# A change to a kernel

A Trainium2 kernel in raw Bass. Each change is traced through the code before it is run; then its result is given, and at the end why.

## The inputs

From the reference program:

~~~python
D_MODEL = 1024
BATCH = 1
SEQ = 512
DEPTH = 1
MEM_LEN = 256
EPS = 1e-6
S5_WIDTH = 512
S5_GROUP = 16
S5_GROUPS = S5_WIDTH // S5_GROUP
S5_STATE = 64
SGU_WIDTH = 1024
SGU_HEADS = 8
SGU_HEAD_DIM = SGU_WIDTH // SGU_HEADS
CHUNK = 128
XATTN_HEADS = 4
XATTN_HEAD_DIM = D_MODEL // XATTN_HEADS
D_FF = ((8 * D_MODEL // 3 + 255) // 256) * 256
OFF_U = S5_WIDTH
OFF_V = OFF_U + SGU_WIDTH
OFF_GA = OFF_V + SGU_WIDTH
OFF_GB = OFF_GA + D_MODEL
IN_COLS = OFF_GB + D_MODEL
DEPTH_2 = 2
HEAD_DIM = 64
BLOCK = 128
ROPE_THETA = 10000.0
FOX_HEADS = 8
DSA_HEADS = 8
IDX_HEADS = 4
IDX_DIM = 64
DSA_TOPK_MAX = 256
RET_HEADS = 8
SWA_Q_HEADS = 8
SWA_KV_HEADS = 2
SWA_WINDOW = 128
N_BRANCH = 4
BRANCH_WIDTH = 8 * HEAD_DIM
D_FF_2 = 2816
CONV_WIDTH = 3
N_IN = sum(COL_SIZES)
_drawn_inputs = setup_inputs
def setup_inputs(seed=0):
    out = dict(first_inputs(seed))
    for name, value in second_inputs(seed + 1).items():
        if name != "x":
            out[name + "_2"] = value
    return out
def setup_inputs(seed=0):
    import zlib
    import numpy as np
    out = dict(_drawn_inputs(seed))
    spreads = {}
    factors = {'s5_lam_re': 64.0,
     'sgu_ln_g': 6.073,
     'sgu_ln_b': 6.312,
     'sgu_bias': 3.577,
     'xattn_norm_g': 8.0,
     'mem_norm_g': 6.455,
     'forget_bias_2': 31.544,
     'ret_norm_2': 5.306,
     'attn_sinks_2': 59.47,
     'conv_b_2': 4.88,
     'final_norm_2': 7.737,
     'ffn_norm_g': 6.608,
     'ffn_norm_2': 3.678}
    for name, (base, spread) in spreads.items():
        noise = np.random.default_rng([zlib.crc32(name.encode()), seed]).standard_normal(out[name].shape)
        drawn = base * np.exp(spread * noise) if base else spread * noise
        out[name] = __import__('jax').numpy.asarray(drawn.astype(out[name].dtype))
    for name, factor in factors.items():
        out[name] = (out[name] * factor).astype(out[name].dtype)
    return out
~~~

## The kernel

This version passes the check below. Parts that the changes do not touch are left out, as marked.

~~~python
from contextlib import ExitStack
import numpy as np
import concourse.bass as bass
from concourse import mybir
ALU = mybir.AluOpType
ACT = mybir.ActivationFunctionType
F32 = mybir.dt.float32
F32R = mybir.dt.float32r
AXX = mybir.AxisListType.X
P = 128
T = 512
NB = T // P
D = 1024
KD = D // P
# ... lines 15 to 19 left out
H = 8
HD = 64
# ... lines 22 to 37 left out
MF, MW, MVB, MVD, MIX2 = 0, 8, 12, 76, 204
SLOTS = 8
ARENA = 27776
SPLITS = 4
# ... lines 42 to 55 left out
PRIMED = 1
class Ring:
    def __init__(self):
        self.slot, self.split, self.before, self.landed, self.units = {}, {}, {}, {}, {}
        self.room, self.split_room = {}, {}
        at = before = 0
        pieces, owner, split_owner = [0] * SLOTS, [0] * SLOTS, [0] * SPLITS
        stages = [("a", 0, pad_units(FIRST))] + [("b", l, pad_units(LAYER)) for l in range(LAYERS)]
        for stage, l, parts in stages:
            for part in parts:
                reps, body = (part[1], part[2]) if part[0] == "loop" else (1, part)
# ... lines 67 to 94 left out
              "xo0", "xo1", "ss_ff", (5, ["upa", "upb"]), "upc", "dn0", "dn1", "ss_fin"]
JOBS_LAYER = ["vecs", "ss_at", "mix1", "mix2", "ix1", "ix2", "ix3", "qB", "qA", "kA", "lf", "vA",
              "ft", "fb0", "fb1", "tA", "tB", "qC", "kC", "vC", "qD", "gC", "tC", "tD",
# ... lines 98 to 103 stand in the diff
        seq, count = 0, [0, 0]
        for stage, l, jobs in [("a", 0, JOBS_FIRST)] + [("b", l, JOBS_LAYER) for l in range(LAYERS)] + [
                ("c", 0, JOBS_LAST)]:
            for job in jobs:
                reps, body = job if isinstance(job, tuple) else (1, [job])
                for i in range(reps):
# ... lines 110 to 115 left out
    def nth(self, name, l=0, i=0):
        v = self.before[(name, 0, 0)]
        for reg, other in ((l, (1, 0)), (i, (0, 1))):
            if (name,) + other in self.before:
                v = v + reg * (self.before[(name,) + other] - self.before[(name, 0, 0)])
        return v
# ... lines 122 to 160 left out
W_AT, W_FF, W_RET, W_CB, W_C2, W_C0, W_C1 = 0, 8, 16, 20, 64, 108, 152
W_ROWS1, W_ROWS2 = 108, 88
def two_blocks(nc, I, out):
    ring, jobs = Ring(), Jobs()
    ds = bass.ds
    with ExitStack() as ctx:
        def sb(name, *shape):
            return ctx.enter_context(nc.sbuf_tensor(name, [P, *shape], F32))
# ... lines 169 to 172 left out
        S = Signals()
# ... lines 174 to 176 left out
        drained = [S["half0_drained"], S["half1_drained"]]
        ps = [ctx.enter_context(nc.psum_tensor(f"half{h}", [P, 4 * T], F32)) for h in range(2)]
# ... lines 179 to 185 left out
        C, at = {}, 0
# ... lines 187 to 191 left out
        vec = sb("vec", W_ROWS1 + W_ROWS2)
        vec0 = sb("vec0", V_ROWS)
        rms = sb("rms", T)
        qz = sb("qz", 2, T)
# ... lines 196 to 198 left out
        with nc.sbuf_tensor("arena", [P, ARENA], F32) as arena:
# ... lines 200 to 209 left out
        def banks(h, n=4, w=T):
            return ps[h][:, 0:n * T].rearrange("p (a b) -> p a b", b=T)[:, :, 0:w]
# ... lines 212 to 243 left out
        Q, K, V = A(0, NB, T), A(2048, NB, T), A(4096, NB, T)
        qB, gC, qD = A(6144, NB, T), K, Q
        mix1, mix2 = A(8192, NB, T), A(10240, NB, MIX2)
        kBB, kII, kDD = A(11056, T), A(11568, T), A(4096, 2, T)
        selb = A(12080, 1280)
        logit = A(13360, 2, 1280)
        probT = A(15920, 1280)
        fb, part = A(17200, H, T), A(17200, NB, T)
        otm = A(21296, NB, T)
        yAH, yAL, yBH, yBL = R(23344, NB, T), R(25392, NB, T), R(6144, NB, T), R(11056, NB, T)
        yCH, yCL, yDH, yDL = R(19248, NB, T), R(2048, NB, T), R(0, NB, T), R(4096, NB, T)
# ... lines 255 to 265 left out
        causal = [(0, 0, 128, 896, 0), (1, 0, 256, 1024, 128), (2, 0, 384, 512, 384), (3, 0, 512, 0, 768)]
        window = [(0, 0, 128, 896, 0), (1, 0, 256, 1024, 128), (2, 128, 256, 512, 384), (3, 256, 256, 0, 640)]
        forward = [(0, 512, 0, 0), (1, 384, 512, 512), (2, 256, 1024, 896), (3, 128, 896, 1152)]
        def turned_blocks(blocks):
            return [(j, b, k0, at) for j in range(NB) for b, k0, n, _, at in blocks if k0 <= j * P < k0 + n]
        def nth_head(br, l):
            return l * (4 * H) + ("fox", "dsa", "ret", "swa").index(br) * H
        def nth_soft(br, l):
            return l * (3 * H) + ("fox", "dsa", "swa").index(br) * H
        def done(eng, name, l=0, i=0):
            eng.wait_ge(weights_used, ring.at(ring.before, name, ring.units[name] - 1, l, i) + 1)
        def plain(eng):
# ... lines 278 to 284 stand in the diff
                    assert ring.at(table, name, u, 0, reps) == ring.at(table, after, u, 0, 0)
        def lin(w, r0, c0):
            return lambda u: [(slice(0, 512), w[ds(r0 + u * P, P), ds(c0, 512)])]
        block = ctx.enter_context(nc.Block())
        @block.sync
        def _(sp):
            sp.dma_start(x_in, I["x"].rearrange("(b p) d -> p b d", p=P)).then_inc(S["x_loaded"], 16)
            def load(name, pieces, l=0, i=0):
                for u in range(ring.units[name]):
# ... lines 294 to 298 left out
                    for cols, src in pieces(u):
                        sp.dma_start(slot[:, s, cols], src).then_inc(landed[s], 16)
# ... lines 301 to 327 left out
            with sp.Fori(0, LAYERS) as l:
                r = l * D
                sp.wait_ge(S["vecs_turned"], 1)
                sp.wait_ge(S["merged_b"], PRIMED + l * 6)
                seen = S["layer_vecs_loaded"]
                for at, n, key in ((W_AT, 8, "attn_norm_2"), (W_FF, 8, "ffn_norm_2"), (W_RET, 4, "ret_norm_2"), (W_CB, 44, "conv_b_2")):
                    sp.dma_start(vrow[at:at + n, 0, :], I[key][ds(l, 1), :].rearrange("o (r p) -> (o r) p", p=P)).then_inc(seen, 16)
                taps = I["conv_w_2"]
                sp.dma_start(vrow[W_C2:W_C2 + 44, 0, :], taps[ds(l * 3 + 2, 1), :].rearrange("o (r p) -> (o r) p", p=P)).then_inc(seen, 16)
                sp.dma_start(vrow[0:88, 1, :], taps[ds(l * 3, 2), :].rearrange("o (r p) -> (o r) p", p=P)).then_inc(seen, 16)
                sp.dma_start(sink[:, :], I["attn_sinks_2"][ds(l, 1), :].to_broadcast([P, H])).then_inc(seen, 16)
                sp.dma_start(fbias[0:H, :], I["forget_bias_2"][ds(l, 1), :].rearrange("o h -> h o")).then_inc(seen, 16)
                def cols(*pieces):
# ... lines 341 to 374 left out
        def _(pe):
            def fill(name, l=0, i=0):
                h, n = jobs.half[name], jobs.nth(name, l, i)
                if not isinstance(n, int) or n > 0:
                    pe.wait_ge(drained[h], n)
                return ps[h]
            def linear(name, act, l=0, i=0, n=T, tokens=None, cols=512, ready=None):
                o = fill(name, l, i)
                last = ring.units[name] - 1
                for k in range(last + 1):
# ... lines 385 to 388 left out
                    high, rest = act(k)
# ... lines 390 to 422 left out
            pe.sem_inc(S["s5_out"], PRIMED)
# ... lines 424 to 463 left out
            with pe.Fori(0, 2) as c:
# ... lines 465 to 475 left out
                def out_of_states(t):
                    e, d, j = t // 8, t % 8 // 4, t % 4
                    pe.wait_ge(S["s5_back_dve"], c * 16 + t + 1)
                    pe.wait_ge(S["s5_back_pool"], PRIMED + c * 16 + t + 1)
                    if t % 8 == 0:
                        pe.wait_ge(S["s5_y_read"], PRIMED + c * 2)
# ... lines 482 to 494 left out
            pe.wait_ge(S["s5_y_read"], PRIMED + 4)
# ... lines 496 to 578 left out
            with pe.Fori(0, LAYERS) as l:
# ... lines 580 to 587 left out
                pe.wait_ge(S["roped"], PRIMED + l * 5 + 1)
# ... lines 589 to 607 left out
                for b in range(NB):
                    if b == 0:
                        plain(pe)
# ... lines 611 to 613 left out
                for g in range(2):
                    o = fill(f"bfb{g}", l)
                    for h in range(4):
                        for n, part_of_sum in enumerate((fFH, fFL)):
# ... lines 618 to 632 stand in the diff
                    def head(i, p, last):
# ... lines 634 to 640 stand in the diff
                            scores(i + 1, p)
                        pe.wait_ge(S["heads_turned_read"], nth_soft(br, l) + h + 1)
                        pe.wait_ge(S["heads_out_read"], PRIMED + nth_head(br, l) + h)
# ... lines 644 to 654 stand in the diff
                    head(3, 0, True)
                    head(3, 1, True)
                    pe.wait_ge(S["heads_out_read"], PRIMED + nth_head(br, l) + H)
                def turn_out(name):
                    o = fill(name, l)
                    for c in range(NB):
                        for b in range(NB):
# ... lines 662 to 671 stand in the diff
                linear("bvC", stream, l, tokens=NB)
                for name in ("bqD", "bgC"):
                    pe.wait_ge(drained[jobs.half[name]], jobs.nth(name, l))
                pe.wait_ge(S["roped"], PRIMED + l * 5 + 4)
                read_out(pe, "bvC", l)
                def ret_scores(i, p):
                    h = i * 2 + p
                    pe.wait_ge(S["heads_staged"], nth_head("ret", l) + h + 1)
                    pe.wait_ge(S["heads_scores_read"], PRIMED + nth_head("ret", l) + h)
                    for j, n, at, _ in forward:
                        mm = pe.matmul(ps[0][:, at:at + n], qz[:, p, j * P:j * P + P],
                                       Q[:, ds(i, 1), j * P:T].rearrange("p a b -> p (a b)"), start=True, stop=True)
                    mm.then_inc(S["heads_scores"], 1)
                def ret_out(i, p):
                    h = i * 2 + p
                    pe.wait_ge(S["heads_scores_read"], PRIMED + nth_head("ret", l) + h + 1)
                    pe.wait_ge(S["heads_out_read"], PRIMED + nth_head("ret", l) + h)
                    for b in range(NB):
                        for j in range(b + 1):
                            at = forward[j][3] + (b - j) * P
                            mm = pe.matmul(ps[1][:, 3 * T + b * HD:3 * T + b * HD + HD], logit[:, p, at:at + P],
                                           V[:, j, ds(i * P + p * HD, HD)], start=(j == 0), stop=(j == b))
# ... lines 694 to 700 left out
                ret_scores(3, 1)
                ret_out(3, 0)
                ret_out(3, 1)
# ... lines 704 to 714 stand in the diff
                        linear(f"bgt{n}", stream, l, c)
                        if n == 2:
                            pe.wait_ge(S["yc_split"], l + 1)
                        linear(f"bbr{n}", split(high, rest), l, c)
                linear("bwo0", halves(merged_bH, merged_bL), l, ready=lambda k: (S[f"merged_b_split{k // 4}"], l + 1))
                linear("bwo1", halves(merged_bH, merged_bL), l)
                square_sum("bss_ff", l)
                with pe.Fori(0, 5) as i:
                    linear("bupa", stream, l, i, ready=normed("bss_ff", l))
# ... lines 724 to 736 left out
        def _(act):
# ... lines 738 to 748 left out
            def evac(dst, src, h, func=ACT.Copy, **kw):
                act.activation(dst, src, func, **kw).then_inc(drained[h], 1)
            def round_units(name, l, i, units, cols):
                for u in units:
                    s, p = ring.slot[(name, u)], ring.split[(name, u)]
                    act.wait_ge(landed[s], ring.at(ring.landed, name, u, l, i))
                    free = ring.at(ring.before, name, u, l, i) + ring.split_room[(name, u)]
                    if not isinstance(free, int) or free > 0:
                        act.wait_ge(weights_used, free)
                    act.activation(wH[:, p, 0:cols], slot[:, s, 0:cols], ACT.Copy).then_inc(weights_high, 1)
            def ahead(name, l=0, i=0, cols=512):
                round_units(name, l, i, range(SPLITS), cols)
            def others(name, l=0, i=0, cols=512):
                round_units(name, l, i, range(SPLITS, ring.units[name]), cols)
            def square_first(name, src):
                act.activation(squares(name), src, ACT.Square).then_inc(S["squared_first"], 1)
# ... lines 765 to 774 left out
            def round_norm(name, l=0):
                for k in range(KD):
                    act.wait_ge(S["normed_chunk"], split_chunks(name, l) + k + 1)
                    act.activation(nH[:, k, :], squares(name)[:, k, :], ACT.Copy).then_inc(S["normed_high"], 1)
# ... lines 779 to 798 left out
            R = [row[0:32, n, :] for n in range(24)]
# ... lines 800 to 806 left out
            act.activation(R[13], R[11], ACT.Sin, bias=half_pi[0:32, :], scale=-TWO_PI).then_inc(S["s5_circle"], 1)
# ... lines 808 to 829 left out
            with act.Fori(0, 2) as c:
                act.wait_ge(S["s5_out"], PRIMED + c * 16)
# ... lines 832 to 837 left out
                def turns(t):
# ... lines 839 to 841 left out
                    act.activation(whole[:, t % 2, :], rms[:, :], ACT.Identity, scale=rate, bias=rounder).then_inc(S["s5_turns"], 1)
                turns(0)
                turns(1)
                for t in range(16):
# ... lines 846 to 848 left out
                    if t >= 3:
                        act.wait_ge(S["s5_back_dve"], c * 16 + t - 2)
                        act.wait_ge(S["s5_back_pool"], PRIMED + c * 16 + t - 2)
# ... lines 852 to 858 left out
            act.wait_ge(S["s5_y_read"], PRIMED + 4)
            act.activation(uT, uT, ACT.Gelu_apprx_tanh).then_inc(S["s5_gelu"], 1)
            act.wait_ge(S["s5_gelu"], 1)
            act.activation(yH, uT, ACT.Copy).then_inc(S["ya_high"], 1)
# ... lines 863 to 867 left out
            act.activation(yH, uT, ACT.Copy).then_inc(S["ya_high"], 1)
# ... lines 869 to 884 left out
            act.activation(mH, mT, ACT.Copy).then_inc(S["mem_high"], 1)
# ... lines 886 to 890 left out
            with act.Fori(0, 2) as c:
# ... lines 892 to 894 left out
                for n, (key, then) in enumerate((("ga", "gb"), ("gb", None))):
                    done(act, "a" + key, 0, c)
                    act.wait_ge(drained[jobs.half["apa"]], jobs.nth("apa", 0, c) + (n - 1))
# ... lines 898 to 904 left out
            def round_merged(c, ready, merged, high, signal):
                act.wait_ge(*ready)
                act.activation(high[c], merged[:, 4 * c:4 * c + 4, :], ACT.Copy).then_inc(signal, 1)
# ... lines 908 to 942 left out
            def x_exp(h):
                act.wait_ge(S["x_max"], h + 1)
                p, half = h % 2, jobs.half[f"axs{h}"]
                for b in range(NB):
                    ins = act.activation(xp[:, p, b, :], ps[half][:, b * M:b * M + M], ACT.Exp, scale=float((D // 4) ** -0.5),
                                         bias=stat[:, 64 + 4 * p + b:65 + 4 * p + b], accum_out=stat[:, 72 + 4 * p + b:73 + 4 * p + b])
                ins.then_inc(drained[half], 1)
# ... lines 950 to 952 left out
            def x_outs(h):
                act.wait_ge(S["x_out"], h + 1)
                act.activation(xoH[:, 2 * h:2 * h + 2, :], banks(jobs.half[f"axv{h}"], n=2), ACT.Copy).then_inc(S["xo_high"], 1)
# ... lines 956 to 974 left out
            def round_ff(raw, g):
                act.activation(ffH[:, ds(g * 2, 2), :], raw, ACT.Copy).then_inc(S["ff_high"], 1)
# ... lines 977 to 979 left out
            def silu_a(name, p, i=0):
                done(act, name, 0, i)
                act.activation(sg_a[:, p, :, :], banks(jobs.half[name], n=2), ACT.Silu).then_inc(S["silu_a"], 1)
# ... lines 983 to 1004 left out
            with act.Fori(0, LAYERS) as l:
# ... lines 1006 to 1009 left out
                ahead("bmix1", l)
                root("bss_at", l)
                round_norm("bss_at", l)
                def rope_read(name, dst, turn_no):
                    done(act, name, l)
                    act.wait_ge(S["roped"], PRIMED + l * 5 + turn_no)
                    h = jobs.half[name]
                    act.activation(dst, banks(h), ACT.Copy)
                    for r in range(0, P, 32):
                        ins = act.activation(part[r:r + 32, :, :], banks(h)[r ^ 32:(r ^ 32) + 32, :, :], ACT.Copy)
# ... lines 1020 to 1027 stand in the diff
                evac(mix2, banks(h, w=MIX2), h)
                act.wait_ge(S["roped"], PRIMED + l * 5 + 1)
                for r in (0, HD):
                    act.activation(kBB[r:r + HD, :], mix1[0:HD, 2, :], ACT.Copy)
                    ins = act.activation(kII[r:r + HD, :], mix1[HD:P, 2, :], ACT.Copy)
                ins.then_inc(S["kk_copied"], 1)
                for b in range(1, NB):
                    act.wait_ge(S["index_dots"], l * 3 + b)
                    act.wait_ge(S["index_scored"], PRIMED + l * 3 + b - 1)
# ... lines 1037 to 1051 left out
                evac(fx[0:H, :], ps[h][0:H, 0:T], h, ACT.Identity, bias=fbias[0:H, :])
# ... lines 1053 to 1056 left out
                act.activation(fe[0:H, :], fe[0:H, :], ACT.Ln, bias=ones[0:H, 0:1]).then_inc(S["forget_log"], 1)
                others("bvA", l)
                ahead("bqC", l)
                done(act, "bvA", l)
                evac(V, banks(jobs.half["bvA"]), jobs.half["bvA"])
                act.wait_ge(S["forget_turned"], l * 2 + 2)
                h = jobs.half["bft"]
                evac(ftm[:, :, :], ps[h][:, 0:NB * H].rearrange("p (b h) -> p b h", h=H), h)
                for g in range(2):
                    act.wait_ge(S["forget_spread"], l * 2 + g + 1)
                    h = jobs.half[f"bfb{g}"]
                    evac(fb[:, 4 * g:4 * g + 4, :], banks(h), h)
# ... lines 1069 to 1075 stand in the diff
                            act.wait_ge(S["heads_inverse"], PRIMED + nth_soft(br, l) + h - 1)
                        act.wait_ge(S["heads_scores_read"], PRIMED + nth_head(br, l) + h + 1)
                        if sinks:
                            act.activation(stat[:, 88 + 4 * p:92 + 4 * p], stat[:, 64 + 4 * p:68 + 4 * p], ACT.Exp,
                                           bias=sink[:, ds(h, 1)])
                        for b, _, n, _, at in blocks:
                            ins = act.activation(logit[:, p, at:at + n], logit[:, p, at:at + n], ACT.Exp,
                                                 bias=stat[:, 64 + 4 * p + b:65 + 4 * p + b],
                                                 accum_out=stat[:, 72 + 4 * p + b:73 + 4 * p + b])
                        ins.then_inc(S["heads_probs"], 1)
                    n = len(turned_blocks(blocks)) * P
                    def head(i, p, last):
                        h = i * 2 + p
                        if not last:
# ... lines 1090 to 1096 stand in the diff
                            exps(i + 1, 0)
# ... lines 1098 to 1103 stand in the diff
                    head(3, 0, True)
                    head(3, 1, True)
                def turn_out(name, k, high):
                    act.wait_ge(S["y_turned"], l * 4 + k)
# ... lines 1108 to 1116 stand in the diff
                rope_read("bqC", Q, 2)
                others("bkC", l)
                ahead("bvC", l)
                rope_read("bkC", K, 3)
                others("bvC", l)
                ahead("bqD", l)
                done(act, "bvC", l)
                evac(V, banks(jobs.half["bvC"]), jobs.half["bvC"])
# ... lines 1125 to 1129 left out
                def ret_head(i, p, last):
                    h = i * 2 + p
                    if not last:
                        act.wait_ge(S["heads_scores"], nth_head("ret", l) + h + 1)
                        act.wait_ge(S["heads_scores_read"], PRIMED + nth_head("ret", l) + h + 1)
                        ret_stage(i + 1, p)
                    act.wait_ge(S["heads_out"], nth_head("ret", l) + h + 1)
                    act.activation(otm[:, :, ds(i * P + p * HD, HD)], ps[1][:, 3 * T:3 * T + NB * HD]
                                   .rearrange("p (b d) -> p b d", d=HD), ACT.Copy).then_inc(S["heads_out_read"], 1)
                act.wait_ge(S["roped"], PRIMED + l * 5 + 4)
# ... lines 1140 to 1149 left out
                act.activation(stat[:, 0:32], stat[:, 32:64], ACT.Sqrt, bias=eps, scale=1.0 / HD).then_inc(S["group_std"], 1)
                others("bqD", l)
                ahead("bgC", l)
                rope_read("bqD", qD, 4)
                for g in range(2):
                    for r in (0, HD):
                        ins = act.activation(kDD[r:r + HD, g, :], mix1[HD * g:HD * g + HD, 3, :], ACT.Copy)
                ins.then_inc(S["kk_copied"], 1)
# ... lines 1158 to 1172 stand in the diff
                        act.wait_ge(drained[jobs.half["bbr0"]], jobs.nth("bbr0", l, c) + (n - 1))
                        h = jobs.half[f"bgt{n}"]
# ... lines 1175 to 1182 stand in the diff
                square_half("bss_ff", l)
                others("bwo1", l)
                ahead("bupa", l)
# ... lines 1186 to 1188 left out
                def conv_last(name, g, p, i=0):
                    done(act, name, l, i)
# ... lines 1191 to 1231 left out
        def _(dve):
            link = Chain(dve, S["dve_step"])
            for name in ("heads_scores_read", "heads_out_read", "heads_inverse", "s5_y_read", "roped", "index_scored", "merged_b"):
                dve.sem_inc(S[name], PRIMED)
# ... lines 1236 to 1264 left out
            def rest(part, whole_value, high):
                return dve.tensor_tensor(part, whole_value, plainly(high), ALU.subtract)
# ... lines 1267 to 1272 left out
            def add_back(jobs_of, name, l=0, next_l=0):
# ... lines 1274 to 1276 left out
                dve.tensor_tensor(hT[:, 0:4, :], hT[:, 0:4, :], banks(h), ALU.add).then_inc(S["residual"], 1)
                dve.wait_ge(S["residual"], parts + 1)
                dve.sem_inc(drained[h], 1)
# ... lines 1280 to 1282 left out
                for k in range(4):
                    dve.tensor_tensor(hT[:, 4 + k, :], hT[:, 4 + k, :], banks(h)[:, k, :], ALU.add).then_inc(S["residual"], 1)
                dve.wait_ge(S["residual"], parts + 5)
                dve.sem_inc(drained[h], 1)
# ... lines 1287 to 1291 left out
            R = [row[0:32, n, :] for n in range(24)]
# ... lines 1293 to 1335 left out
            with dve.Fori(0, 2) as c:
# ... lines 1337 to 1341 left out
                def rotate(t):
                    dve.wait_ge(S["s5_driven"], c * 16 + t + 1)
                    dve.wait_ge(S["s5_trig"], c * 16 + t + 1)
                    dve.wait_ge(S["s5_out"], PRIMED + c * 16 + (t - 2 if t >= 3 else 0))
# ... lines 1346 to 1349 left out
                def scan(t):
                    p, d = t % 2, t % 8 // 4
                    dve.wait_ge(S["s5_z"], c * 16 + t + 1)
                    dve.wait_ge(S["s5_back_pool"], PRIMED + c * 16 + (t - 1 if t >= 2 else 0))
# ... lines 1354 to 1364 left out
                def output(e):
                    dve.wait_ge(S["s5_out"], PRIMED + c * 16 + 8 * e + 8)
# ... lines 1367 to 1382 left out
            rest(yL, uT, yH).then_inc(S["ya_split"], 1)
# ... lines 1384 to 1387 left out
            rest(yL, uT, yH).then_inc(S["ya_split"], 1)
# ... lines 1389 to 1405 left out
            rest(mL, mT, mH).then_inc(S["mem_split"], 1)
            read_out(dve, "azu0")
            read_out(dve, "azu1")
            for g in range(2):
# ... lines 1410 to 1415 left out
                ins.then_inc(drained[half], 1)
# ... lines 1417 to 1419 left out
            for g in range(2):
# ... lines 1421 to 1423 left out
                rest(zuL[:, half, :], zu[:, half, :], zuH[:, half, :]).then_inc(S["yb_split"], 1)
            dve.wait_ge(S["yb_split"], 2)
            with dve.Fori(0, 2) as c:
# ... lines 1427 to 1429 left out
                dve.tensor_tensor(merged_a[:, ds(c * 4, 4), :], banks(h), gate_a[0], ALU.mult).then_inc(drained[h], 1)
# ... lines 1431 to 1433 left out
                dve.tensor_tensor(gate_a[1], banks(h), gate_a[1], ALU.mult).then_inc(S["gated_a"], 1)
# ... lines 1435 to 1438 left out
                dve.sem_inc(drained[h], 1)
            dve.wait_ge(S["merged_a_high"], 2)
            rest(merged_aL[:, 4:8, :], merged_a[:, 4:8, :], merged_aH[1]).then_inc(S["merged_a_split1"], 1)
# ... lines 1442 to 1457 left out
            def x_rest(h):
                dve.wait_ge(S["xo_high"], h + 1)
                half, two = jobs.half[f"axv{h}"], slice(2 * h, 2 * h + 2)
                rest(xoL[:, two, :], banks(half, n=2), xoH[:, two, :]).then_inc(drained[half], 1)
# ... lines 1462 to 1473 left out
            def ff_rest(raw, g, n):
                dve.wait_ge(S["ff_high"], n + 1)
                rest(ffL[:, ds(g * 2, 2), :], raw, ffH[:, ds(g * 2, 2), :]).then_inc(S["ff_split"], 1)
            def gate_up(name, g, p, i=0):
                dve.wait_ge(S["silu_a"], g + 1)
                h = jobs.half[name]
                dve.tensor_tensor(ff_raw[:, p, :, :], sg_a[:, p, :, :], banks(h)[:, 2:4, :], ALU.mult).then_inc(drained[h], 1)
# ... lines 1481 to 1490 left out
            with dve.Fori(0, LAYERS) as l:
                read_out(dve, "bvecs", l)
                split_norm("bss_at", vec[:, W_AT:W_AT + KD], l)
                def rope(name, buf, n):
                    read_out(dve, name, l)
                    turned = Chain(dve, S["rope_step"], l * 10 + n * 2)
                    cos, sin = (C[x].unsqueeze(1).to_broadcast([P, NB, T]) for x in ("cos", "sin"))
                    turned(dve.tensor_tensor(buf, buf, cos, ALU.mult))
# ... lines 1499 to 1504 stand in the diff
                dve.tensor_scalar(wi, mix2[:, :, MW:MW + 4], float(4 ** -0.5 * 64 ** -0.5), None, ALU.mult)\
                   .then_inc(S["index_weights"], 1)
                dve.wait_ge(S["index_weights"], l + 1)
                steps = Chain(dve, S["index_step"], l * 12)
                for b in range(1, NB):
# ... lines 1510 to 1515 left out
                    dve.tensor_tensor(score[b], score[b], C["cmask"][:, T - n:T], ALU.add).then_inc(S["index_scored"], 1)
                assert steps.n == 12
                dve.wait_ge(S["index_scored"], PRIMED + l * 3 + 3)
                plain(dve)
                with dve.Fori(0, TOPK // 8) as r:
                    taken = Chain(dve, S["topk_step"], l * (6 * TOPK // 8) + r * 6)
                    best = [None] + [stat[:, 112 + 8 * (b - 1):120 + 8 * (b - 1)] for b in range(1, NB)]
                    for b in range(1, NB):
                        plain(dve)
                        taken(dve.max(best[b], score[b]))
                    for b in range(1, NB):
                        plain(dve)
                        taken(dve.match_replace(score[b], best[b], score[b], GONE))
                dve.tensor_copy(selb[:, 0:P], C["cmask"][:, T - P:T])
                for b in range(1, NB):
                    at = causal[b][4]
# ... lines 1532 to 1538 stand in the diff
                steps(dve.tensor_scalar(fx[0:H, :], fx[0:H, :], 0.0, None, ALU.min))
                steps(dve.tensor_tensor(fx[0:H, :], fx[0:H, :], fe[0:H, :], ALU.subtract))
                dve.tensor_tensor_scan(fF[0:H, :], ones[0:H, 0:1].to_broadcast([H, T]), fx[0:H, :], 0.0, ALU.mult, ALU.add)\
                   .then_inc(S["forget_sum"], 1)
                dve.wait_ge(S["forget_sum"], l + 1)
# ... lines 1544 to 1550 stand in the diff
                        biases = {b: bias(b, k0, n, to, h) for b, k0, n, _, to in blocks}
                        if br == "fox":
                            if not first:
                                dve.wait_ge(S["heads_turned"], nth_soft(br, l) + h - 1)
                            for b, k0, n, at, to in blocks:
                                ins = dve.scalar_tensor_tensor(out=logit[:, p, to:to + n], in0=biases[b], scalar=ftm[:, b, ds(h, 1)],
                                                               in1=fb[:, ds(h, 1), k0:k0 + n].rearrange("p a b -> p (a b)"),
                                                               op0=ALU.add, op1=ALU.subtract)
                                biases[b] = logit[:, p, to:to + n]
                            ins.then_inc(S["fox_biased"], 1)
                            dve.wait_ge(S["fox_biased"], l * H + h + 1)
# ... lines 1562 to 1568 stand in the diff
                        if sinks:
                            dve.tensor_scalar(mx, mx, sink[:, ds(h, 1)], None, ALU.max).then_inc(S["sink_max"], 1)
                            dve.wait_ge(S["sink_max"], l * H + h + 1)
                        dve.tensor_scalar(mx, mx, -1.0, None, ALU.mult).then_inc(S["heads_scores_read"], 1)
                    def head(i, p, last):
# ... lines 1574 to 1576 left out
                        dve.wait_ge(S["heads_out"], nth_head(br, l) + h + 1)
                        total = stat[:, 72 + 4 * p:76 + 4 * p]
                        if sinks:
                            dve.tensor_tensor(total, total, stat[:, 88 + 4 * p:92 + 4 * p], ALU.add).then_inc(S["sink_sum"], 1)
                            dve.wait_ge(S["sink_sum"], l * H + h + 1)
# ... lines 1582 to 1591 stand in the diff
                    head(3, 0, True)
                    head(3, 1, True)
                def y_rest(name, k, part, high):
                    dve.wait_ge(S["y_high"], l * 4 + k)
                    h = jobs.half[name]
                    rest(part, banks(h), high).then_inc(drained[h], 1)
                read_out(dve, "bft", l)
# ... lines 1599 to 1606 stand in the diff
                def ret_decayed(i, p):
                    h = i * 2 + p
                    dve.wait_ge(S["ret_decay"], l * H + h + 1)
                    dve.wait_ge(S["heads_scores"], nth_head("ret", l) + h + 1)
                    for j, n, at, to in forward:
                        ins = dve.tensor_tensor(logit[:, p, to:to + n], ps[0][:, at:at + n], decay[:, p, 0:n], ALU.mult)
                    ins.then_inc(S["heads_scores_read"], 1)
                plain(dve)
# ... lines 1615 to 1617 left out
                dve.wait_ge(S["heads_out_read"], PRIMED + nth_head("ret", l) + H)
                grouped = otm.rearrange("p b (h d) -> p (b h) d", d=HD)
# ... lines 1620 to 1622 left out
                steps(dve.tensor_scalar(mean, mean, 1.0 / HD, None, ALU.mult))
                dve.tensor_tensor(grouped, grouped, wide(mean, HD), ALU.subtract).then_inc(S["group_centred"], 1)
                dve.wait_ge(S["group_squared"], l + 1)
                dve.tensor_reduce(var, gsq.rearrange("p b (h d) -> p (b h) d", d=HD), AXX, ALU.add).then_inc(S["group_var"], 1)
                dve.wait_ge(S["group_std"], l + 1)
                steps(dve.reciprocal(mean, mean))
# ... lines 1629 to 1643 stand in the diff
                        read_out(dve, f"bgt{n}", l, c)
                        done(dve, f"bbr{n}", l, c)
                        h = jobs.half[f"bbr{n}"]
                        sums = merged_b[:, ds(c * 4, 4), :]
                        gate = gate_b[n % 2]
                        dve.tensor_tensor(gate if n else sums, banks(h), gate, ALU.mult).then_inc(S["gated_b"], 1)
                        dve.wait_ge(S["gated_b"], l * 8 + c * 4 + n + 1)
                        if n:
                            dve.tensor_tensor(sums, sums, gate, ALU.add).then_inc(S["merged_b"], 1)
                            dve.wait_ge(S["merged_b"], PRIMED + l * 6 + c * 3 + n)
                        dve.sem_inc(drained[h], 1)
                dve.wait_ge(S["merged_b_high"], l * 2 + 2)
                rest(merged_bL[:, 4:8, :], merged_b[:, 4:8, :], merged_bH[1]).then_inc(S["merged_b_split1"], 1)
                add_back("bwo", "bss_ff", l, l)
                split_norm("bss_ff", vec[:, W_FF:W_FF + KD], l)
                def conv_group(name, g, p, i=0):
# ... lines 1660 to 1670 left out
                    ins.then_inc(drained[h], 1)
# ... lines 1672 to 1681 left out
        def _(pool):
# ... lines 1683 to 1688 left out
            pool.sem_inc(S["s5_back_pool"], PRIMED)
# ... lines 1690 to 1703 left out
            pool.wait_ge(S["normed_split"], KD)
# ... lines 1705 to 1723 left out
            pool.wait_ge(S["s5_y_read"], PRIMED + 4)
            pool.memset(qz[:, :, :], 0.0).then_inc(S["zeros_set"], 1)
# ... lines 1726 to 1791 left out
~~~

## The check

Each version is built for the chip and then run in the instruction-level simulator with its race detector on. The run must end, and the outputs must be finite and agree with the reference within bounds. A version can fail by a data race, a semaphore race, a deadlock, NaN or inf, wrong values, a read of memory that it has not written, or a refusal by the build. The simulator fills memory that was never written with NaN and refuses most reads of bytes that still belong to an earlier tile.

## Change 1, to the kernel above

~~~diff
--- before.py
+++ after.py
@@ -98,6 +98,7 @@
               (2, [f"{s}{n}" for n in range(4) for s in ("gt", "br")]), "wo0", "wo1", "ss_ff",
               (5, ["upa", "upb"]), "upc", "dn0", "dn1"]
 JOBS_LAST = ["ss_fin", "out0", "out1"]
+AFTER = {"fox": ("btA", "btB"), "dsa": ("btB", "bqC"), "swa": ("btD", "bgt0")}
 class Jobs:
     def __init__(self):
         self.half, self.before = {}, {}
@@ -278,7 +279,7 @@
             eng.nop(nofuse=True)
         def read_out(eng, name, l=0, i=0):
             eng.wait_ge(drained[jobs.half[name]], jobs.nth(name, l, i) + 1)
-        for name, reps, after in (("aupa", 5, "aupc"), ("bupa", 5, "bupc")):
+        for name, reps, after in (("aupa", 5, "aupc"), ("bupa", 5, "bupc"), ("bgt0", 2, "bwo0")):
             for u in range(ring.units[name]):
                 assert ring.slot[(name, u)] == ring.slot[(after, u)] and ring.split_room[(name, u)] == ring.split_room[(after, u)]
                 for table in (ring.before, ring.landed):
@@ -618,15 +619,16 @@
                             mm = pe.matmul(o[:, h * T:h * T + T], onehot[0:H, 4 * g + h, :], part_of_sum[0:H, :],
                                            start=(n == 0), stop=(n == 1))
                     mm.then_inc(S["forget_spread"], 1)
-                def attend(br, blocks, keys, values, after):
-                    for name in after:
-                        pe.wait_ge(drained[jobs.half[name[0]]], jobs.nth(name[0], l, name[1]))
+                def attend(br, blocks, keys, values, after, meanwhile=None):
+                    scored, turned_half = (ps[jobs.half[name]] for name in after)
+                    def half_free(name):
+                        pe.wait_ge(drained[jobs.half[name]], jobs.nth(name, l))
                     def scores(i, p):
                         h = i * 2 + p
                         pe.wait_ge(S["heads_staged"], nth_head(br, l) + h + 1)
                         pe.wait_ge(S["heads_scores_read"], PRIMED + nth_head(br, l) + h)
                         for b, k0, n, at, _ in blocks:
-                            mm = pe.matmul(ps[0][:, at:at + n], qz[:, p, b * P:b * P + P], keys(i, k0, n),
+                            mm = pe.matmul(scored[:, at:at + n], qz[:, p, b * P:b * P + P], keys(i, k0, n),
                                            start=True, stop=True)
                         mm.then_inc(S["heads_scores"], 1)
                     turned = turned_blocks(blocks)
@@ -634,7 +636,7 @@
                         h = i * 2 + p
                         pe.wait_ge(S["heads_probs"], nth_soft(br, l) + h + 1)
                         for n, (j, b, k0, at) in enumerate(turned):
-                            mm = pe.transpose(ps[1][:, n * P:n * P + P],
+                            mm = pe.transpose(turned_half[:, n * P:n * P + P],
                                               logit[:, p, at + j * P - k0:at + j * P - k0 + P], ident)
                         mm.then_inc(S["heads_turned"], 1)
                         if not last:
@@ -644,11 +646,16 @@
                         for b in range(NB):
                             mine = [(n, j) for n, (j, bb, _, _) in enumerate(turned) if bb == b]
                             for n, j in mine:
-                                mm = pe.matmul(ps[1][:, 3 * T + b * HD:3 * T + b * HD + HD], probT[:, n * P:n * P + P],
+                                mm = pe.matmul(turned_half[:, 3 * T + b * HD:3 * T + b * HD + HD], probT[:, n * P:n * P + P],
                                                values(j, i, p), start=(n == mine[0][0]), stop=(n == mine[-1][0]))
                         mm.then_inc(S["heads_out"], 1)
+                    half_free(after[0])
                     scores(0, 0)
                     scores(0, 1)
+                    if meanwhile:
+                        meanwhile()
+                    half_free(after[1])
+                    plain(pe)
                     with pe.Fori(0, 3) as i:
                         head(i, 0, False)
                         head(i, 1, False)
@@ -662,10 +669,10 @@
                             mm = pe.transpose(o[:, c * T + b * P:c * T + b * P + P], otm[:, b, c * P:c * P + P], ident)
                     mm.then_inc(S["y_turned"], 1)
                 attend("fox", causal, lambda i, k0, n: K[:, ds(i, 1), k0:k0 + n].rearrange("p a b -> p (a b)"),
-                       lambda j, i, p: V[:, j, ds(i * P + p * HD, HD)], (("btA", 0), ("btB", 0)))
-                turn_out("btA")
+                       lambda j, i, p: V[:, j, ds(i * P + p * HD, HD)], AFTER["fox"])
                 attend("dsa", causal, lambda i, k0, n: kBB[:, k0:k0 + n],
-                       lambda j, i, p: mix2[:, j, MVB:MVB + HD], (("btB", 0), ("bqC", 0)))
+                       lambda j, i, p: mix2[:, j, MVB:MVB + HD], AFTER["dsa"],
+                       lambda: turn_out("btA"))
                 turn_out("btB")
                 for name in ("bqC", "bkC"):
                     linear(name, stream, l)
@@ -704,11 +711,12 @@
                 pe.wait_ge(S["heads_out_read"], PRIMED + nth_head("ret", l) + H)
                 linear("bqD", stream, l)
                 linear("bgC", stream, l)
-                pe.wait_ge(S["group_normed"], l + 1)
-                turn_out("btC")
+                def turn_normed():
+                    pe.wait_ge(S["group_normed"], l + 1)
+                    turn_out("btC")
                 pe.wait_ge(S["kk_copied"], l * 2 + 2)
                 attend("swa", window, lambda i, k0, n: kDD[:, ds(i // 2, 1), k0:k0 + n].rearrange("p a b -> p (a b)"),
-                       lambda j, i, p: mix2[:, j, ds(i // 2 * HD + MVD, HD)], (("btD", 0), ("bgt0", 0)))
+                       lambda j, i, p: mix2[:, j, ds(i // 2 * HD + MVD, HD)], AFTER["swa"], turn_normed)
                 turn_out("btD")
                 with pe.Fori(0, 2) as c:
                     for n, (high, rest) in enumerate(((yAH, yAL), (yBH, yBL), (yCH, yCL), (yDH, yDL))):
@@ -1020,8 +1028,16 @@
                     ins.then_inc(drained[h], 1)
                 others("bmix1", l)
                 ahead("bmix2", l, cols=MIX2)
-                rope_read("bmix1", mix1, 0)
-                others("bmix2", l, cols=MIX2)
+                done(act, "bmix1", l)
+                act.wait_ge(S["roped"], PRIMED + l * 5)
+                h = jobs.half["bmix1"]
+                act.activation(mix1[:, 0:2, :], banks(h, n=2), ACT.Copy)
+                for r in range(0, P, 32):
+                    if r == HD:
+                        round_units("bmix2", l, 0, range(SPLITS, SPLITS + 2), MIX2)
+                    ins = act.activation(part[r:r + 32, 0:2, :], banks(h, n=2)[r ^ 32:(r ^ 32) + 32, :, :], ACT.Copy)
+                ins.then_inc(S["mix1_copied"], 1)
+                round_units("bmix2", l, 0, range(SPLITS + 2, KD), MIX2)
                 ahead("bqB", l)
                 done(act, "bmix2", l)
                 h = jobs.half["bmix2"]
@@ -1069,7 +1085,8 @@
                 def stage(br, src, i, p, scale=HD ** -0.5):
                     act.activation(qz[HD * p:HD * p + HD, p, :], src[HD * p:HD * p + HD, ds(i, 1), :]
                                    .rearrange("p a b -> p (a b)"), ACT.Copy, scale=scale).then_inc(S["heads_staged"], 1)
-                def attend(br, blocks, src, sinks=False):
+                def attend(br, blocks, src, sinks=False, meanwhile=None):
+                    turned_half = ps[jobs.half[AFTER[br][1]]]
                     def exps(i, p, first=False):
                         h = i * 2 + p
                         if not first:
@@ -1090,7 +1107,7 @@
                             act.wait_ge(S["heads_scores"], nth_head(br, l) + h + 1)
                             stage(br, src, i + 1, p)
                         act.wait_ge(S["heads_turned"], nth_soft(br, l) + h + 1)
-                        act.activation(probT[:, 0:n], ps[1][:, 0:n], ACT.Copy).then_inc(S["heads_turned_read"], 1)
+                        act.activation(probT[:, 0:n], turned_half[:, 0:n], ACT.Copy).then_inc(S["heads_turned_read"], 1)
                         if p == 0:
                             exps(i, 1)
                         elif not last:
@@ -1098,6 +1115,8 @@
                     stage(br, src, 0, 0)
                     stage(br, src, 0, 1)
                     exps(0, 0, True)
+                    if meanwhile:
+                        meanwhile()
                     with act.Fori(0, 3) as i:
                         head(i, 0, False)
                         head(i, 1, False)
@@ -1108,9 +1127,8 @@
                     act.activation(high, banks(jobs.half[name]), ACT.Copy).then_inc(S["y_high"], 1)
                 read_out(act, "bqA", l)
                 attend("fox", causal, Q)
-                turn_out("btA", 1, yAH)
                 act.wait_ge(S["roped"], PRIMED + l * 5 + 2)
-                attend("dsa", causal, qB)
+                attend("dsa", causal, qB, meanwhile=lambda: turn_out("btA", 1, yAH))
                 turn_out("btB", 2, yBH)
                 others("bqC", l)
                 ahead("bkC", l)
@@ -1158,15 +1176,15 @@
                 others("bgC", l)
                 done(act, "bgC", l)
                 evac(gC, banks(jobs.half["bgC"]), jobs.half["bgC"], ACT.Silu)
-                read_out(act, "btC", l)
-                act.activation(yCH, gC, ACT.Copy).then_inc(S["y_high"], 1)
+                def gated_high():
+                    read_out(act, "btC", l)
+                    act.activation(yCH, gC, ACT.Copy).then_inc(S["y_high"], 1)
                 act.wait_ge(S["roped"], PRIMED + l * 5 + 5)
-                attend("swa", window, qD, sinks=True)
+                attend("swa", window, qD, sinks=True, meanwhile=gated_high)
+                ahead("bgt0", l)
                 turn_out("btD", 4, yDH)
                 with act.Fori(0, 2) as c:
                     for n in range(4):
-                        if n == 0:
-                            ahead("bgt0", l, c)
                         others(f"bgt{n}", l, c)
                         ahead(f"bbr{n}", l, c)
                         done(act, f"bgt{n}", l, c)
@@ -1175,8 +1193,9 @@
                         evac(gate_b[n % 2], banks(h), h, ACT.Sigmoid)
                         if n < 3:
                             ahead(f"bgt{n + 1}", l, c)
+                        else:
+                            ahead("bgt0", l, c + 1)
                 round_merged(0, (S["merged_b"], PRIMED + l * 6 + 3), merged_b, merged_bH, S["merged_b_high"])
-                ahead("bwo0", l)
                 round_merged(1, (S["merged_b"], PRIMED + l * 6 + 6), merged_b, merged_bH, S["merged_b_high"])
                 others("bwo0", l)
                 ahead("bwo1", l)
@@ -1499,6 +1518,16 @@
                     turned(dve.tensor_tensor(part, part, sin, ALU.mult))
                     dve.tensor_tensor(buf, buf, part, ALU.add).then_inc(S["roped"], 1)
                     dve.wait_ge(S["roped"], PRIMED + l * 5 + n + 1)
+                done(dve, "bmix1", l)
+                dve.wait_ge(S["roped"], PRIMED + l * 5)
+                h = jobs.half["bmix1"]
+                dve.tensor_copy(mix1[:, 2:4, :], banks(h)[:, 2:4, :])
+                for r in range(0, P, 32):
+                    ins = dve.tensor_copy(part[r:r + 32, 2:4, :], banks(h)[r ^ 32:(r ^ 32) + 32, 2:4, :])
+                ins.then_inc(S["mix1_swapped"], 1)
+                dve.wait_ge(S["mix1_swapped"], l + 1)
+                dve.wait_ge(S["mix1_copied"], l + 1)
+                dve.sem_inc(drained[h], 1)
                 rope("bmix1", mix1, 0)
                 read_out(dve, "bmix2", l)
                 wi = stat[:, 96:112].rearrange("p (b h) -> p b h", h=4)
@@ -1532,7 +1561,6 @@
                     ins = dve.tensor_scalar(selb[:, at:at + (b + 1) * P], score[b], GONE, NEG, ALU.not_equal, ALU.mult)
                 ins.then_inc(S["selected"], 1)
                 dve.wait_ge(S["selected"], l + 1)
-                rope("bqB", qB, 1)
                 dve.wait_ge(S["forget_log"], l + 1)
                 dve.tensor_copy(onehot[0:H, :, :], ident[0:H, 0:H].unsqueeze(2).to_broadcast([H, H, P]))
                 steps = Chain(dve, S["forget_sum_step"], l * 2)
@@ -1544,7 +1572,9 @@
                 dve.tensor_copy(fFH[0:H, :], fF[0:H, :]).then_inc(S["forget_high"], 1)
                 dve.wait_ge(S["forget_high"], l + 1)
                 rest(fFL[0:H, :], fF[0:H, :], fFH[0:H, :]).then_inc(S["forget_split"], 1)
-                def attend(br, blocks, bias, sinks=False):
+                rope("bqB", qB, 1)
+                def attend(br, blocks, bias, sinks=False, meanwhile=None):
+                    scored, turned_half = (ps[jobs.half[name]] for name in AFTER[br])
                     def scores(i, p, first=False):
                         h = i * 2 + p
                         mx = stat[:, 64 + 4 * p:68 + 4 * p]
@@ -1562,7 +1592,7 @@
                         dve.wait_ge(S["heads_scores"], nth_head(br, l) + h + 1)
                         plain(dve)
                         for b, k0, n, at, to in blocks:
-                            ins = dve.tensor_tensor_reduce(logit[:, p, to:to + n], ps[0][:, at:at + n], biases[b], 1.0, -3e38,
+                            ins = dve.tensor_tensor_reduce(logit[:, p, to:to + n], scored[:, at:at + n], biases[b], 1.0, -3e38,
                                                            ALU.add, ALU.max, mx[:, b:b + 1])
                         ins.then_inc(S["heads_max"], 1)
                         dve.wait_ge(S["heads_max"], nth_soft(br, l) + h + 1)
@@ -1582,10 +1612,12 @@
                         dve.reciprocal(stat[:, 80 + 4 * p:84 + 4 * p], total).then_inc(S["heads_inverse"], 1)
                         dve.wait_ge(S["heads_inverse"], PRIMED + nth_soft(br, l) + h + 1)
                         dve.tensor_tensor(otm[:, :, ds(i * P + p * HD, HD)],
-                                          ps[1][:, 3 * T:3 * T + NB * HD].rearrange("p (b d) -> p b d", d=HD),
+                                          turned_half[:, 3 * T:3 * T + NB * HD].rearrange("p (b d) -> p b d", d=HD),
                                           wide(stat[:, 80 + 4 * p:84 + 4 * p], HD), ALU.mult).then_inc(S["heads_out_read"], 1)
                     scores(0, 0, True)
                     scores(0, 1, True)
+                    if meanwhile:
+                        meanwhile()
                     with dve.Fori(0, 3) as i:
                         head(i, 0, False)
                         head(i, 1, False)
@@ -1599,8 +1631,8 @@
                 read_out(dve, "bfb0", l)
                 read_out(dve, "bfb1", l)
                 attend("fox", causal, lambda b, k0, n, to, h: C["cmask"][:, T - n:T])
-                y_rest("btA", 1, yAL, yAH)
-                attend("dsa", causal, lambda b, k0, n, to, h: selb[:, to:to + n])
+                attend("dsa", causal, lambda b, k0, n, to, h: selb[:, to:to + n],
+                       meanwhile=lambda: y_rest("btA", 1, yAL, yAH))
                 y_rest("btB", 2, yBL, yBH)
                 rope("bqC", Q, 2)
                 rope("bkC", K, 3)
@@ -1629,15 +1661,16 @@
                 dve.tensor_tensor(grouped, grouped, wide(mean, HD), ALU.mult).then_inc(S["group_normed"], 1)
                 rope("bqD", qD, 4)
                 read_out(dve, "bgC", l)
-                dve.wait_ge(S["y_turned"], l * 4 + 3)
-                h = jobs.half["btC"]
-                for c in range(NB):
-                    ins = dve.scalar_tensor_tensor(out=gC[:, c, :], in0=ps[h][:, c * T:c * T + T], scalar=vec[:, W_RET + c:W_RET + c + 1],
-                                                   in1=gC[:, c, :], op0=ALU.mult, op1=ALU.mult)
-                ins.then_inc(drained[h], 1)
-                dve.wait_ge(S["y_high"], l * 4 + 3)
-                rest(yCL, gC, yCH).then_inc(S["yc_split"], 1)
-                attend("swa", window, lambda b, k0, n, to, h: C["band"][:, 2 * P - n:2 * P], sinks=True)
+                def gated():
+                    dve.wait_ge(S["y_turned"], l * 4 + 3)
+                    h = jobs.half["btC"]
+                    for c in range(NB):
+                        ins = dve.scalar_tensor_tensor(out=gC[:, c, :], in0=ps[h][:, c * T:c * T + T], scalar=vec[:, W_RET + c:W_RET + c + 1],
+                                                       in1=gC[:, c, :], op0=ALU.mult, op1=ALU.mult)
+                    ins.then_inc(drained[h], 1)
+                    dve.wait_ge(S["y_high"], l * 4 + 3)
+                    rest(yCL, gC, yCH).then_inc(S["yc_split"], 1)
+                attend("swa", window, lambda b, k0, n, to, h: C["band"][:, 2 * P - n:2 * P], sinks=True, meanwhile=gated)
                 y_rest("btD", 4, yDL, yDH)
                 with dve.Fori(0, 2) as c:
                     for n in range(4):
~~~

### Trace

1. The hunks in order.
   - `AFTER` names, per branch, the two jobs whose PSUM halves hold scores and turned blocks.
   - The slot assertion gains `("bgt0", 2, "bwo0")`.
   - PE `attend`: `ps[0]`/`ps[1]` become `scored`/`turned_half`, the two half waits are split, and `meanwhile` runs after the first two scores.
   - PE: `turn_out("btA")` moves into dsa, and `turn_out("btC")` into swa.
   - ACT: mix1 is read for banks 0 and 1 only, with `mix1_copied`; the mix2 rounding is interleaved.
   - ACT: `turn_out("btA")` and the yC rounding move into `meanwhile`; `ahead("bgt0")` and `ahead("bwo0")` move.
   - DVE: copies banks 2 and 3 of mix1, then does `sem_inc(drained[h])`.
   - DVE: `rope("bqB", qB, 1)` moves from before the forget sums to after `forget_split`.
   - DVE `attend`, `y_rest("btA")` and `gated` follow the PE changes.

2. Halves. The way `Jobs` assigns halves is left out. If jobs alternate, btA and btB differ, bqC shares btA's half, and bgt0 shares btC's. Fox then scores in half(btA) and turns in half(btB); dsa does the reverse; swa scores in half(btD) and turns in half(btC).

3. Fox into dsa. Can dsa's first scores overwrite a fox result that is still being read? PE ends fox with `pe.wait_ge(S["heads_out_read"], PRIMED + nth_head(br, l) + H)`. All eight out reads are then complete, and each out follows the `heads_turned_read` wait. `turn_out("btA")` then writes fox's scored half, whose last DVE read came before head 7's probabilities. Both are ordered.

4. dsa's `meanwhile`. The order on PE is scores 0, scores 1, btA transposes, `half_free("bqC")`, heads. ACT does stage 0, stage 1, exps 0, then reads btA. DVE does scores 0, scores 1, then `y_rest`, whose `drained` increment feeds `half_free("bqC")`. Is there a cycle? Scores 1 on PE needs DVE's scores 0, which needs only scores 0 and staging. ACT's exps 0 needs DVE's scores 0. Nothing waits backwards.

5. `otm` under that delay. DVE's first dsa write into `otm` waits for `heads_out`, incremented by a PE matmul issued after the btA transposes. The Trainium skill's TensorE page states that matmuls start and complete in program order, and that a transpose is a matmul in transpose mode. Ordered. yAH at 23344 and yAL at 25392 lie clear of logit (13360 to 15920) and probT (to 17200).

6. swa's `meanwhile`. `gC` is `K`, columns 2048 to 4096; `kDD` is at 4096, over V; yCH is 19248 to 21296; yCL is over gC, written elementwise in place as before. swa's arena buffers are qD at 0, kDD, mix2, logit, probT and otm, so the delayed yC work touches none of the first five. For otm, PE waits for `group_normed` and issues btC's transposes before the first swa out. `half_free("bgt0")` counts btC's drain, which `gated` makes after DVE's two score passes. This closes.

7. mix1. ACT reads banks 0 and 1, DVE banks 2 and 3, so the engines do not share a bank; the Trainium skill's PSUM page makes the collision per bank and quadrant. Each DVE copy has one PSUM input. `part` and mix1 are written in disjoint chunks 0:2 and 2:4. DVE waits for `mix1_swapped` and `mix1_copied` at l+1 before its single `drained` increment, and `rope` waits through `read_out`. Layer 0 starts at 0 and reaches 1 on each. Ordered.

8. Weights. `round_units` takes units 4 and 5 and then 6 and 7, the same order as `others`. For c = 0, `ahead("bgt0", l, 1)` prepares the next trip; for c = 1 it has index 2, which the new assertion equates with bwo0. The rounding sequence per ring is unchanged. The ring contents are left out, so whether the assertion holds is not visible.

9. The moved rope. Before, DVE ran `rope("bqB", qB, 1)`, then waited for `forget_log`, then made the sums up to `forget_split`. Now the sequence is
   `rest(fFL...).then_inc(S["forget_split"], 1)`
   `rope("bqB", qB, 1)`.
   Its count stays right: rope 0 takes `roped` to PRIMED+1, this one to PRIMED+2, before bqC's. ACT's qB staging waits for PRIMED + l*5 + 2. So the semaphore order holds.

10. What does the rope touch? `turned(dve.tensor_tensor(part, part, sin, ALU.mult))` writes `part`, and `dve.tensor_tensor(buf, buf, part, ALU.add)` reads it. The layout is `fb, part = A(17200, H, T), A(17200, NB, T)`. `part` covers 17200 to 19248 and `fb` covers 17200 to 21296. `fb[:, 0:4, :]` is exactly `part`. Who orders the fb writes after the rope?

11. ACT after `forget_log` is printed without a gap: `others("bvA")`, `ahead("bqC")`, `done`, the V evacuation, a wait on `forget_turned`, the ftm evacuation, then
    `act.wait_ge(S["forget_spread"], l * 2 + g + 1)`
    `evac(fb[:, 4 * g:4 * g + 4, :], banks(h), h)`.
    There is no `roped` wait at PRIMED + l*5 + 2 here; that one stands later, before dsa. An earlier ACT wait for that count could not exist, because DVE now needs `forget_log` from ACT first.

12. Could `forget_spread` carry the order? PE multiplies `onehot` by `fFH` and `fFL`, which DVE supplies by `forget_split`. In the old order that increment followed the whole rope, whose end waits on `roped`, so the chain rope, split, spread, fb was ordered. Now `forget_split` precedes the rope, and the printed spread loop has no other wait besides `fill`, which concerns PSUM drains. bqB's own drain comes from ACT's `rope_read`, not from DVE's rope. PE lines 589 to 607 and 611 to 613 are left out; the last printed `roped` wait on PE before this is PRIMED + l*5 + 1, which is mix1's rope.

13. In layer 0, DVE increments `forget_split`, then starts cos and sin passes of 2048 fp32 elements per partition and an add. PE meanwhile spreads four heads and ACT writes fb into 17200 to 19248. Nothing printed orders the write with the sin product or the final add. DVE may add forget sums into qB, or multiply part of fb by sin. `read_out(dve, "bfb0", l)` only makes DVE wait after the rope; it does not hold ACT back.

14. Weighing: the half swaps, the deferred turns, mix1 and the weight order hold up as far as the lines show. The unordered pair is ACT's fb evacuation against DVE's rope of bqB over `part`. It is met in layer 0, and the race detector needs only the missing order. Forecast: a data race in SBUF. The residual doubt is a PE wait in the omitted lines.

Verdict before the run: it fails with a data race (chance of passing: 7 in 100).

### Result

The version failed with a data race.

~~~text
RaceCondition: Single-core race (core 0)
WRITE(arena) without proper synchronization with prior op READ(arena) which is DVE instruction #653, but this WRITE is only synchronized with DVE instructions through #650.
Prior Instruction I-17148 : DVE TensorTensor wait:S[rope_step]>=R[DVE_tmp_17145] out=[dt.float32@arena_set+6144:[[27776, 128], [1, 2048]]] in=[dt.float32@arena_set+6144:[[27776, 128], [1, 2048]], dt.float32@arena_set+17200:[[27776, 128], [1, 2048]]] op=AluOpType.add  update:S[roped]++1
Current Instruction I-13963 : ACT Activation wait:S[forget_spread]>=R[Activation_tmp_13898] out=[dt.float32@arena_set+17200:[[27776, 128], [1, 2048]]] in=[dt.float32@half1_set:[[2048, 128], [1, 2048]], 0, 1, 0] func=ActivationFunctionType.Copy  update:S[half1_drained]++1
~~~

## Trying a fix

Steps 9 to 13 found it: DVE instruction #653 is the add of `rope("bqB", qB, 1)` reading `part` at 17200; I-13963 is ACT's g = 0 `fb` evacuation there. `forget_spread` no longer implies the rope, so ACT needs `roped` at `PRIMED + l * 5 + 2`.

~~~diff
--- before.py
+++ after.py
@@ -1079,4 +1079,5 @@
                 h = jobs.half["bft"]
                 evac(ftm[:, :, :], ps[h][:, 0:NB * H].rearrange("p (b h) -> p b h", h=H), h)
+                act.wait_ge(S["roped"], PRIMED + l * 5 + 2)
                 for g in range(2):
                     act.wait_ge(S["forget_spread"], l * 2 + g + 1)
~~~

The rope's final add makes the awaited increment, so both products and the add precede ACT's write to `fb`. No cycle appears: the rope needs only bqB's drain, which ACT's earlier `rope_read` supplies, and DVE reaches it without any `fb` data. The forget sums stay ahead of the rope. The residual risk is a later fault that this race hid, perhaps in DVE's mix1 copies or the weight slots, whose earlier users are left out. Chance of passing: 80 in 100.

The patched version passed the check.

The pass confirms that the rope wait closes the race and that no deadlock follows; the patched version was not run on a chip. It cures the fault. The forget sums stay ahead of the rope, but ACT gives up evacuating `fb[:, 4:8, :]`, which `part` does not cover, beside the rope. ACT's same `roped` wait before dsa is now redundant. The forecast's `rope_read` for bqB rests on left-out lines.

## Why change 1 failed

The rule comes from the code's aliasing: a semaphore increment orders only the work before it, so a release sent ahead of a block says nothing of that block's use of shared columns. Before the change, the rope ended ahead of `forget_split`, and that order protected the `fb` writes. A chip is exposed too: the Trainium skill's architecture page calls unsynced concurrent access to the same memory a real hazard.

The trace in hindsight. The forecast of the change was right, and by the real cause, which steps 10 to 13 found. One false step: step 1 says "`ahead("bgt0")` and `ahead("bwo0")` move"; `ahead("bwo0", l)` is deleted, its work taken by `ahead("bgt0", l, c + 1)` at c = 1. Step 12 left open PE's omitted lines; the race report shows that no wait there covers the rope's add. Steps 2, 3, 6 and 8 rested on the left-out half assignment and ring tables; the patched version keeps those edits, including the slot assertion, and passes in the simulator.

To carry over. When a block that uses a scratch region is moved past the semaphore increment that releases another engine, look up every name aliased to that region and check that each conflicting access of the other engine is still ordered after the block's last read or write of those bytes, directly or through another semaphore.
